# A change to a kernel

A Trainium2 kernel in raw Bass. Each change is traced through the code before it is run; then its result is given, and at the end why.

## The inputs

From the reference program:

~~~python
D_MODEL = 1024
BATCH = 1
SEQ = 1024
DEPTH = 1
N_MIXERS = 2
MLSTM_HEADS = 4
MLSTM_DK = 128
MLSTM_DV = D_MODEL // MLSTM_HEADS
MLSTM_CHUNK = 128
QK_WIDTH = MLSTM_HEADS * MLSTM_DK
V_WIDTH = MLSTM_HEADS * MLSTM_DV
N_GATE_COLS = 4 * MLSTM_HEADS
MLSTM_IN_WIDTH = 2 * QK_WIDTH + 2 * V_WIDTH + N_GATE_COLS
FORGET_BIAS = 3.0
POOL_WINDOWS = (2, 4, 8, 16)
POOL_GROUPS = len(POOL_WINDOWS)
POOL_GROUP_WIDTH = D_MODEL // POOL_GROUPS
D_FF = 4 * D_MODEL
PLE_DIM = 256
N_MLSTM_LAYERS = (DEPTH + N_MIXERS - 1) // N_MIXERS
N_POOL_LAYERS = DEPTH // N_MIXERS
EPS = 1e-6
RWKV_HEADS = 8
RWKV_HEAD_DIM = 64
RWKV_WIDTH = RWKV_HEADS * RWKV_HEAD_DIM
DECAY_LORA = 64
ICLR_LORA = 64
GN_EPS = 64e-5
ATT_HEADS = 8
ATT_HEAD_DIM = 64
ATT_WIDTH = ATT_HEADS * ATT_HEAD_DIM
KV_LATENT = 128
IDX_HEADS = 8
IDX_HEAD_DIM = 64
TOPK_MAX = 256
Q_BLOCK = 128
NUM_BUCKETS = 32
MAX_DISTANCE = 128
NORM_EPS = 1e-6
N_SHIFT = 3 * RWKV_WIDTH + DECAY_LORA + ICLR_LORA
N_IN = sum(COL_SIZES)
def setup_inputs(seed=0):
    out = dict(first_inputs(seed))
    for name, value in second_inputs(seed + 1).items():
        if name != "x":
            out[name + "_2"] = value
    return out
def setup_inputs(seed=0):
    import zlib
    import numpy as np
    out = dict(_drawn_inputs(seed))
    spreads = {}
    factors = {'norm_ple': 8.0,
     'ple_gate_b': 8.0,
     'ada_b_2': 5.023,
     'norm_g_2': 4.541,
     'w2_2': 5.173,
     'a0_2': 2.76,
     'k_k_2': 74.681,
     'k_a_2': 3.061,
     'lnx_g_2': 58.431,
     'lnx_b_2': 200.0,
     'kv_norm_g_2': 8.0,
     'w_uk_2': 4.048,
     'rel_bias_2': 23.42}
    for name, (base, spread) in spreads.items():
        noise = np.random.default_rng([zlib.crc32(name.encode()), seed]).standard_normal(out[name].shape)
        drawn = base * np.exp(spread * noise) if base else spread * noise
        out[name] = __import__('jax').numpy.asarray(drawn.astype(out[name].dtype))
    for name, factor in factors.items():
        out[name] = (out[name] * factor).astype(out[name].dtype)
    return out
~~~

## The kernel

This version passes the check below. Parts that the changes do not touch are left out, as marked.

~~~python
import numpy as np
import concourse.bass as bass
from concourse import mybir
from concourse.alu_op_type import AluOpType as ALU
F32 = mybir.dt.float32
F32R = mybir.dt.float32r
ACT = mybir.ActivationFunctionType
AX = mybir.AxisListType.X
P = 128
T = 1024
D = 1024
HALF = 512
# ... lines 13 to 22 left out
RP = 4
RL = 64
LEVELS = 6
GN_EPS = 64e-5
# ... lines 27 to 34 left out
PARAMS = [("norm_mix", 8), ("norm_mlp", 8), ("norm_ple", 8), ("norm_final", 8), ("head_norm", 8),
          ("ple_gate_b", 8), ("c", 8), ("ada_b", 24), ("norm_g", 8), ("mu", 13), ("w0", 4), ("a0", 4),
          ("k_k", 4), ("k_a", 4), ("r_k", 4), ("lnx_g", 4), ("lnx_b", 4), ("kv_norm", 1),
# ... lines 38 to 42 left out
CONSTS = [("ident", 128), ("ones", 128), ("head_ones", 128), ("causal", 128), ("mask_fwd", 128),
          ("mask_bwd", 128), ("mask_ra", 128), ("levels", LEVELS * RL), ("level0t", RL),
          ("eye2", RL)]
# ... lines 46 to 55 left out
def constant_tile():
# ... lines 57 to 61 left out
    put("ident", (i == j).astype(np.float32))
    put("ones", np.ones((P, P), np.float32))
    put("head_ones", (i // RL == j // RL).astype(np.float32))
# ... lines 65 to 67 left out
    il, t = i % RL, np.arange(RL)[None, :]
# ... lines 69 to 110 left out
class Stream:
    def __init__(self, nc, m, name):
        S = new_semaphore(nc)
# ... lines 114 to 158 left out
    def half_products(self, pe, n, s, hf, tiles):
        m, nc = self.m, self.nc
        for k, (bank, xh, xl, first, final) in enumerate(tiles):
# ... lines 162 to 167 left out
    def multiply(self, pe, units, hi, lo):
        def unit(n, s):
# ... lines 170 to 174 left out
        with pe.Fori(0, units // 2) as i:
            for s in range(2):
                unit(i * 2 + s, s)
        if units % 2:
            unit(units - 1, 0)
    def drain(self, eng, hf, units, take, credit=2, per_unit=None):
# ... lines 181 to 220 left out
        S = new_semaphore(nc)
# ... lines 222 to 243 left out
    def half_product(self, pe, n, bank, hf, hi, lo, taken, before, ready=None):
# ... lines 245 to 258 left out
def load_scan_rows(sp, m, d, c, q):
    src = m.d["scan_rows"][q, scan_row(d, c):scan_row(d, c) + MH].rearrange("r t -> (r t)")
    sp.dma_start(m.tmp[:, 2 * q + d, :], src.partition_broadcast(P)).then_inc(m.rows_loaded[q][d], 16)
def mlstm_front(nc, m):
    S = new_semaphore(nc)
# ... lines 264 to 269 left out
    summed, variance, rooted, inverse = S("in_summed"), S("in_variance"), S("in_rooted"), S("in_inverse")
# ... lines 271 to 283 left out
    gates = m.tmp[0:16, 0:2, :]
    rows = [m.tmp[0:64, n, 0:256] for n in range(8)]
# ... lines 286 to 303 left out
    with nc.Block() as block:
# ... lines 305 to 361 left out
        def _(pe):
            def turn_values(n):
                pe.wait_ge(taken, 2 * n + 2)
                for hf in range(2):
                    if n > V1:
                        pe.wait_ge(v_copied, 2 * (n - V1) + hf - 1)
                    for c in range(4):
                        last = nc.tensor.transpose(m.ps[:, 6 + hf, c * P:(c + 1) * P],
                                                   m.chunk(VSLOT + n % 4, slice(hf * HALF + c * P, hf * HALF + (c + 1) * P)), m.const("ident"))
                    last.then_inc(v_turned, 1)
            def turn_keys(c):
# ... lines 373 to 376 left out
                for h in range(MH):
                    last = nc.tensor.transpose(m.ps[:, 6 + c % 2, h * P:(h + 1) * P],
                                               m.chunk(QK + MH + h, slice(c * L, (c + 1) * L)), m.const("ident"))
# ... lines 380 to 388 left out
            for n in range(2, FRONT):
                for hf in range(2):
                    j = 2 * n + hf
                    st.half_product(pe, n, bank(n, hf), hf, XF, XR, taken, j - BANKS + 1)
                    if n == 2:
# ... lines 394 to 396 left out
                        nc.tensor.matmul(m.ps[:, 6 + hf, :], m.const("ones"), even[:, half(hf)], start=True, stop=True
                                         ).then_inc(summed, 1)
# ... lines 399 to 406 left out
                if n == 11:
                    pe.wait_ge(v_copied, 16)
                    pe.wait_ge(exp_ready, 4)
                    for q, r in enumerate((g, w, em)):
                        nc.tensor.transpose(m.ps[:, 6, 64 * q:64 * q + 64], r, m.const("ident")[0:64, 0:64]
                                            ).then_inc(turned, 1)
        @block.scalar
        def _(act):
# ... lines 415 to 431 left out
            for hf in range(2):
                act.wait_ge(variance, hf + 1)
                nc.scalar.activation(m.rmix[:, half(hf)], m.rmix[:, half(hf)], ACT.Sqrt).then_inc(rooted, 1)
# ... lines 435 to 463 left out
        def _(pool):
# ... lines 465 to 475 left out
            for n in range(2, FRONT):
                if n + 2 < FRONT:
                    st.lo(pool, n + 2)
                if n == 4:
                    nc.gpsimd.memset(m.values[:, :, :, DV:DV + 1], 1.0).then_inc(zeroed, 1)
                    pool.wait_ge(summed, 2)
# ... lines 482 to 484 left out
        def _(dve):
# ... lines 486 to 503 left out
            for hf in range(2):
                dve.wait_ge(summed, hf + 1)
                nc.vector.tensor_scalar(m.rmix[:, half(hf)], m.ps[:, 6 + hf, :], 1.0 / D, EPS, ALU.mult, ALU.add).then_inc(variance, 1)
            for hf in range(2):
                dve.wait_ge(rooted, hf + 1)
                nc.vector.reciprocal(m.rmix[:, half(hf)], m.rmix[:, half(hf)]).then_inc(inverse, 1)
                dve.wait_ge(inverse, hf + 1)
# ... lines 511 to 517 left out
            for n in range(1, FRONT):
# ... lines 519 to 560 left out
                if n == 12:
                    dve.wait_ge(turned, 3)
                    nc.vector.tensor_copy(m.gcols[:], m.ps[:, 6, 0:192].rearrange("p (a b) -> p a b", a=3)
# ... lines 564 to 568 left out
def mlstm_scan(nc, m):
# ... lines 570 to 572 left out
    mxb = [m.tmp[:, d, :] for d in range(2)]
    qi = [m.tmp[:, 2 + d, :] for d in range(2)]
    arg = [m.tmp[:, 4 + d, :] for d in range(2)]
    prob = [m.tmp[:, 6 + d, :] for d in range(2)]
# ... lines 577 to 581 left out
    S = new_semaphore(nc)
# ... lines 583 to 602 left out
    with nc.Block() as block:
# ... lines 604 to 621 left out
        def _(pool):
            for u, (d, c, s) in enumerate(units):
# ... lines 624 to 626 left out
                mask = m.const("mask_bwd" if d else "mask_fwd").unsqueeze(1).to_broadcast([P, MH, L])
# ... lines 628 to 636 left out
        def _(act):
            def decays(u):
# ... lines 639 to 641 left out
                for h in range(MH):
                    a = arg[d][:, h * L:(h + 1) * L]
                    ins = nc.scalar.activation(a, a, ACT.Exp, bias=m.gcols[:, 0, r + h:r + h + 1], scale=-1.0)
# ... lines 645 to 651 left out
            for u, (d, c, s) in enumerate(units):
# ... lines 653 to 656 left out
                for h in range(MH):
                    r = scan_row(d, c) + h
                    ins = nc.scalar.mul(wv[d][:, h, :], m.values[:, c, h, :], m.gcols[:, 1, r:r + 1])
# ... lines 660 to 666 left out
        def _(pe):
# ... lines 668 to 683 left out
            for u, (d, c, s) in enumerate(units):
# ... lines 685 to 704 left out
        def _(dve):
# ... lines 706 to 713 left out
            def normalizers(u):
# ... lines 715 to 719 left out
                nc.vector.scalar_tensor_tensor(x, norm, 1.0, m.gcols[:, 2, r:r + MH], ALU.mult, ALU.max).then_inc(den_step, 1)
# ... lines 721 to 723 left out
                nc.vector.reciprocal(x, x).then_inc(den_ready, 1)
# ... lines 725 to 768 left out
def block_one_tail(nc, m):
    S = new_semaphore(nc)
# ... lines 771 to 781 left out
    summed, variance, rooted, inverse = S("norm_summed"), S("norm_variance"), S("norm_rooted"), S("norm_inverse")
# ... lines 783 to 797 left out
    R = [m.tmp[:, hf, :] for hf in range(2)]
    sq = [m.tmp[:, 2 + q, :] for q in range(2)]
    S1 = [m.tmp[:, 4 + hf, :] for hf in range(2)]
    S2 = [m.tmp[:, 6 + hf, :] for hf in range(2)]
# ... lines 802 to 805 left out
    ss = m.gcols[:, 0, 0:NC * MH]
    hot, relb, brow = m.xtra[0:32, 0:NDIST], m.xtra[0:32, NDIST:NDIST + AH], m.xtra[0:AH, HALF:HALF + NDIST]
    ckv_r = [m.tmp[:, 2 + hf, :] for hf in range(2)]
# ... lines 809 to 822 left out
    with nc.Block() as block:
        @block.sync
        def _(sp):
# ... lines 826 to 834 left out
            def after_attention_unit(i):
# ... lines 836 to 847 left out
                elif i == 10:
                    sp.wait_ge(bias_stored, 16)
                    sp.dma_start(m.d["bias_copies"], m.d["bias_rows"].unsqueeze(1).to_broadcast([AH, P, NDIST])
# ... lines 851 to 882 left out
        def _(pe):
# ... lines 884 to 889 left out
            def token_sums(bank, tile):
                return nc.tensor.matmul(m.ps[:, bank, :], m.const("ones"), tile, start=True, stop=True)
            def turn_heads(f):
                for hf in range(2):
# ... lines 894 to 897 left out
                    for c in range(4):
                        last = nc.tensor.transpose(m.ps[:, 4 + q % 4, c * P:(c + 1) * P],
                                                   m.chunk(HS + 4 * hf + c, slice(f * P, (f + 1) * P)), m.const("ident"))
# ... lines 901 to 921 left out
            for g in range(FF_GROUPS):
                for q in range(KT):
                    n = M0 + g * G + q
                    if g == 0 and q == 0:
                        st.half_product(pe, n, 0, 0, NH_T, NL_T, taken, 2 * n - 3, tiles_ready(n_lo, 0))
                        for hf in range(2):
                            pe.wait_ge(x_added, 2 * KT - 3 + hf)
                            token_sums(4 + hf, S1[hf]).then_inc(summed, 1)
# ... lines 930 to 932 left out
                for q in range(KT):
                    n = M0 + g * G + KT + q
                    full(n, HH_T, HL_T, (lambda hf, g=g: tiles_ready(hid_lo, hf, g * G)) if q == 0 else None)
                    if g == 2 and q == 0:
                        pe.wait_ge(ada_added, PIECES)
                        for c in range(3 * KT):
                            last = nc.tensor.matmul(m.ps[:, 6, c:c + 1], acc[:, c * P:(c + 1) * P], m.const("ones")[:, 0:1],
# ... lines 940 to 958 left out
            for i in range(2 * KT):
# ... lines 960 to 963 left out
                if i == 1:
                    for h in range(2):
                        pe.wait_ge(x2_added, 2 * KT - 3 + h)
                        token_sums(6 + h, S1[h]).then_inc(summed, 1)
# ... lines 968 to 974 left out
            def turn(bank, chunk, hf, done):
                for t in range(4):
                    last = nc.tensor.transpose(m.ps[:, bank, t * P:(t + 1) * P],
                                               m.chunk(chunk, slice(hf * HALF + t * P, hf * HALF + (t + 1) * P)), m.const("ident"))
# ... lines 979 to 990 left out
            def after_unit(i):
                hf, u = divmod(i, NA)
                if u == 2:
                    pe.wait_ge(ckv_squared, hf + 1)
                    nc.tensor.matmul(m.ps[:, 4, :], m.const("ones"), ckv_r[hf], start=True, stop=True).then_inc(ckv_summed, 1)
# ... lines 996 to 1021 left out
        def _(act):
            def square_and_round(j, before, squared, added, done, gain):
# ... lines 1024 to 1029 left out
                nc.scalar.activation(sq[hf] if k else S1[hf], x, ACT.Square).then_inc(squared, 1)
            def root(tile, ready, count, done):
                act.wait_ge(ready, count)
                nc.scalar.activation(tile, tile, ACT.Sqrt).then_inc(done, 1)
# ... lines 1034 to 1051 left out
            for n in range(W0):
# ... lines 1053 to 1056 left out
                if n == 2:
                    act.wait_ge(h_steps, 1)
                    nc.scalar.activation(ss, ss, ACT.Sqrt).then_inc(h_rooted, 1)
# ... lines 1060 to 1070 left out
            for hf in range(2):
                root(R[hf], variance, hf + 1, rooted)
# ... lines 1073 to 1109 left out
            for h in range(2):
                root(R[h], variance, 3 + h, rooted)
# ... lines 1112 to 1151 left out
        def _(pool):
            def add_square(j, before, squared, added):
                k, hf = divmod(j - before, 2)
                if k:
                    pool.wait_ge(squared, 2 * k + hf + 1)
# ... lines 1157 to 1212 left out
        def _(dve):
# ... lines 1214 to 1218 left out
            def token_factor(base, bank, added):
                for hf in range(2):
                    dve.wait_ge(summed, base + hf + 1)
                    nc.vector.tensor_scalar(R[hf], m.ps[:, bank + hf, :], 1.0 / D, EPS, ALU.mult, ALU.add).then_inc(variance, 1)
                for hf in range(2):
                    dve.wait_ge(rooted, base + hf + 1)
                    nc.vector.reciprocal(R[hf], R[hf]).then_inc(inverse, 1)
                dve.wait_ge(inverse, base + 2)
# ... lines 1227 to 1243 left out
            for n in range(W0):
# ... lines 1245 to 1252 left out
                if n == 2:
                    dve.wait_ge(h_rooted, 1)
                    nc.vector.reciprocal(ss, ss).then_inc(h_steps, 1)
                    dve.wait_ge(h_steps, 2)
                if n in (2, 3):
                    for c in range(4 * n - 8, 4 * n - 4):
                        hc = m.chunk(HS + c).rearrange("p (h v) -> p h v", h=MH)
                        nc.vector.tensor_tensor(hc, hc, ss[:, c * MH:(c + 1) * MH].unsqueeze(2).to_broadcast([P, MH, DV]),
# ... lines 1261 to 1352 left out
            def join_inverse(hf):
                for q, tile in enumerate((S2[hf], S1[hf])):
                    dve.wait_ge(j_rooted, 2 * hf + q + 1)
                    nc.vector.reciprocal(tile, tile).then_inc(j_inverse, 1)
# ... lines 1357 to 1368 left out
            def latent_steps(hf, u):
# ... lines 1370 to 1372 left out
                if u == 4:
                    dve.wait_ge(ckv_rooted, hf + 1)
                    nc.vector.reciprocal(ckv_r[hf], ckv_r[hf]).then_inc(ckv_inverse, 1)
# ... lines 1376 to 1445 left out
def index_scores(nc, m):
    S = new_semaphore(nc)
# ... lines 1448 to 1450 left out
    with nc.Block() as block:
# ... lines 1452 to 1477 left out
        def _(act):
            for i, (b, h) in enumerate(units):
# ... lines 1480 to 1488 left out
        def _(dve):
            for i, (b, h) in enumerate(units):
# ... lines 1491 to 1499 left out
                if h == AH - 1:
                    dve.wait_ge(relu_used, i + 1)
                    nc.vector.tensor_tensor(acc[:, n - P:n], acc[:, n - P:n], m.const("causal"), ALU.add).then_inc(masked, 1)
# ... lines 1503 to 1506 left out
HN_ORDER = [12] + [n for p in range(RP) for n in [4 + p, p, 8 + p] + OTHERS[5 * p:5 * p + 5]] + OTHERS[5 * RP:]
# ... lines 1508 to 1514 left out
def select_and_project(nc, m):
    S = new_semaphore(nc)
# ... lines 1517 to 1520 left out
    kk_raw, squared, summed, clamped, rooted = S("kk_raw"), S("kk_squared"), S("kk_summed"), S("kk_clamped"), S("kk_rooted")
    inverse, kk_ready, factor_ready, neg_ready = S("kk_inverse"), S("kk_ready"), S("key_factor"), S("rate_negated")
# ... lines 1523 to 1530 left out
    top8 = m.gcols[:, 0, 0:8]
# ... lines 1532 to 1537 left out
    LONG = 14 * RL
# ... lines 1539 to 1542 left out
    def mixed(unit):
        n = HN_ORDER.index(unit)
        return mixes.index(n) + 1, [R, K, V, LO][unit // 4]
    def key_mix(p):
        return 3 * p + 2
    with nc.Block() as block:
# ... lines 1549 to 1585 left out
        def _(pool):
# ... lines 1587 to 1591 left out
            for j in range(HALVES):
# ... lines 1593 to 1613 left out
                if p is not None:
                    pool.wait_ge(e2_ready, p + 1)
                    nc.gpsimd.tensor_tensor(R, R, X, ALU.mult).then_inc(r_ready, 1)
                    nc.gpsimd.tensor_copy(m.pl[:, p, :], X[:, RL - 1:T:RL]).then_inc(ends_ready, 1)
# ... lines 1618 to 1622 left out
        def _(pe):
# ... lines 1624 to 1632 left out
            def head_sums(done):
                for hf in range(2):
                    nc.tensor.matmul(m.ps[:, 4 + hf, :], m.const("head_ones"), X[:, half(hf)], start=True, stop=True
                                     ).then_inc(done, 1)
            for j in range(HALVES):
                st.half_product(pe, j // 2, j % 4, j % 2, NH, NL, taken, j - 3)
                p = group_at(j, 1)
                if p is not None:
                    lora(p, 1)
                    pe.wait_ge(squared, p + 1)
                    if p:
                        pe.wait_ge(bonus_out, 2 * p)
                    head_sums(summed)
# ... lines 1646 to 1654 left out
        def _(act):
            def drain_mixed(j):
                n, hf = divmod(j, 2)
                unit = HN_ORDER[n]
                q, dst = mixed(unit)
                if q == 1:
                    act.wait_ge(consts_ready, 3)
                else:
                    act.wait_ge(shifted, q - 1)
                    if unit % 4:
                        act.wait_ge([r_stored, rk_stored, bonus_stored][unit // 4], 16 * (unit % 4))
                nc.scalar.mul(dst[:, half(hf)], m.ps[:, j % 4, :], rest_mu[:, unit:unit + 1]).then_inc(mixed_raw, 1)
                nc.scalar.mul(S1[:, 1 + hf * HALF:1 + (hf + 1) * HALF], m.ps[:, j % 4, :], m.par("mu", unit)).then_inc(taken, 1)
            def drain_plain(j):
# ... lines 1669 to 1672 left out
                nc.scalar.activation(m.tmp[:, i % 2, :], m.ps[:, j % 4, :], HN_FUNCS[HN_ORDER[n]]).then_inc(taken, 1)
                act.wait_ge(taken, j + 1)
                act.dma_start(m.d["hn_out"][HN_ORDER[n], hf], m.tmp[:, i % 2, :]).then_inc(stored[i % 2], 16)
# ... lines 1676 to 1680 left out
            for j in range(HALVES):
# ... lines 1682 to 1693 left out
                if p is not None:
# ... lines 1695 to 1699 left out
                    nc.scalar.activation(X, KK, ACT.Square).then_inc(squared, 1)
# ... lines 1701 to 1706 left out
                if p is not None:
                    act.wait_ge(clamped, 2 * (p + 1))
                    nc.scalar.activation(X, X, ACT.Sqrt).then_inc(rooted, 1)
# ... lines 1710 to 1738 left out
        def _(dve):
            def clamp(p):
                for hf in range(2):
                    dve.wait_ge(summed, 2 * p + hf + 1)
                    nc.vector.tensor_scalar(X[:, half(hf)], m.ps[:, 4 + hf, :], 1e-24, None, ALU.max).then_inc(clamped, 1)
            def normalize_keys(p):
                dve.wait_ge(rooted, p + 1)
                for hf in range(2):
                    nc.vector.reciprocal(X[:, half(hf)], X[:, half(hf)]).then_inc(inverse, 1)
                dve.wait_ge(inverse, 2 * (p + 1))
# ... lines 1749 to 1765 left out
            nc.vector.memset(keep[:, 0:LONG:RL], 0.0).then_inc(keep_ready, 1)
# ... lines 1767 to 1788 left out
def sparse_attention(nc, m):
    S = new_semaphore(nc)
# ... lines 1791 to 1810 left out
    with nc.Block() as block:
        @block.sync
        def _(sp):
            for g, dst in enumerate((RK, RV, RB)):
# ... lines 1815 to 1825 left out
        def _(pe):
# ... lines 1827 to 1836 left out
            def turn(u):
# ... lines 1838 to 1843 left out
                for kb in range(b + 1):
                    last = nc.tensor.transpose(m.ps[:, 4 + kb // 4, (kb % 4) * P:(kb % 4 + 1) * P],
                                               s[u % 3][:, kb * P:(kb + 1) * P], m.const("ident"))
# ... lines 1847 to 1867 left out
            def turn_outputs(b):
                pe.wait_ge(o_scaled, b + 1)
                pe.wait_ge(olat_ready, min(AH * (b + 1) + 1, len(units)))
                for q in range(4):
                    last = nc.tensor.transpose(m.ps[:, 6, q * P:(q + 1) * P], otok[:, q * P:(q + 1) * P], m.const("ident"))
                last.then_inc(o_turned, 1)
            N = len(units)
            scores(0)
            for u in range(N + 3):
                if u + 1 < N:
                    scores(u + 1)
                if u < N:
# ... lines 1880 to 1882 left out
                if 1 <= u <= N:
                    values(u - 1)
                if 2 <= u < N + 2:
                    output(u - 2)
        @block.scalar
        def _(act):
# ... lines 1889 to 1904 left out
            for u, (b, h) in enumerate(units):
# ... lines 1906 to 1919 left out
        def _(pool):
            for b in range(NB):
# ... lines 1922 to 1928 left out
                nc.gpsimd.tensor_tensor(bsel[b % 2][:, :, 256 - w:], bwin[:, :, 256 - w:],
                                        sel[:, n - w:n].unsqueeze(1).to_broadcast([P, AH, w]), ALU.add).then_inc(biased, 1)
        @block.vector
        def _(dve):
# ... lines 1933 to 1935 left out
            nc.vector.tensor_scalar(sel0[:, P:2 * P], m.const("causal"), -1.0, DROP, ALU.is_lt, ALU.mult).then_inc(sel_ready, 1)
# ... lines 1937 to 1961 left out
            def scale(b):
                dve.wait_ge(exp_ready, AH * (b + 1))
                rec.done(nc.vector.reciprocal(recip, sums[b % 2]))
# ... lines 1965 to 1967 left out
                nc.vector.tensor_tensor(otok.rearrange("p (h d) -> p h d", h=AH),
                                        m.ps[:, 7, :].rearrange("p (h d) -> p h d", h=AH),
                                        recip.unsqueeze(2).to_broadcast([P, AH, 64]), ALU.mult).then_inc(o_scaled, 1)
# ... lines 1971 to 1982 left out
def rwkv_scan(nc, m):
    S = new_semaphore(nc)
# ... lines 1985 to 2003 left out
    eye = m.const("eye2")
# ... lines 2005 to 2010 left out
    def cell(p):
        return slice(p * RL, p * RL + RL)
    def keys(c, p, hh):
        return m.chunk((RB, RK)[c % 2] + p, slice(c // 2 * P + 64 * hh, c // 2 * P + 64 * hh + 64))
    def values(c, p, hh, rows=slice(None)):
# ... lines 2016 to 2023 left out
    def chunk_cols(c):
        return slice(RL * c, RL * c + RL)
    groups = [(p, par) for p in range(RP) for par in range(2)]
    z_loaded, gb_loaded, attn_gated, attn_hi, attn_lo = S("attn_z_loaded"), S("gb_loaded"), S("attn_gated"), S("attn_hi"), S("attn_lo")
    with nc.Block() as block:
# ... lines 2029 to 2041 left out
        def _(pe):
            def chunk_products(i):
                for par in range(2):
# ... lines 2045 to 2047 left out
                    for p in range(RP):
                        for q, g in enumerate((RB, RK)):
# ... lines 2050 to 2054 left out
            def turn(i):
                A, B = banks(i)
                for par in range(2):
                    pe.wait_ge(mats_masked, 4 * i + par + 1)
                    for p in range(RP):
                        for q, g in enumerate((RB, RK)):
                            last = nc.tensor.matmul(m.ps[tile64(par ^ q), A + par, p * P:(p + 1) * P],
                                                    m.chunk(g + p, chunk_cols(2 * i + par)), m.const("ident"),
# ... lines 2063 to 2065 left out
                for g, at in ((RA, 0), (RV, 256)):
                    for p, par in groups:
                        for hh in range(2):
                            o = tile64(par ^ hh if g == RA else 1 - par)
                            last = nc.tensor.matmul(m.ps[o, B + hh, at + p * RL:at + (p + 1) * RL],
# ... lines 2071 to 2086 left out
            def level(i, l):
# ... lines 2088 to 2099 left out
                for hh in range(2):
# ... lines 2101 to 2104 left out
                    for p in range(RP):
                        for q in (1, 0) if l < LEVELS - 1 else (1,):
                            for par in range(2):
# ... lines 2108 to 2110 left out
                                last = nc.tensor.matmul(m.ps[tile64(par) if q == 0 else o, bank, at + p * RL:at + (p + 1) * RL],
# ... lines 2112 to 2191 left out
        def _(pool):
            nc.gpsimd.memset(st, 0.0).then_inc(zero_state, 1)
            lv = m.const("level0t").unsqueeze(1).to_broadcast([P, RP, RL])
            for i in range(NPAIR):
# ... lines 2196 to 2199 left out
                for n, (par, hh) in enumerate(((0, 0), (0, 1), (1, 0), (1, 1))):
# ... lines 2201 to 2207 left out
                nc.gpsimd.tensor_tensor(invt.rearrange("p (a b) -> p a b", b=RL), x0.rearrange("p (a b) -> p a b", b=RL),
                                        eye.unsqueeze(1).to_broadcast([P, 2 * RP, RL]), ALU.add).then_inc(invt_ready, 1)
# ... lines 2210 to 2257 left out
        def _(dve):
            def by_pair(ap):
                return ap.rearrange("p (a x) -> p a x", a=RP)
            def by_head(ap):
                return ap.rearrange("p (a b) -> p a b", b=RL)
            def mask_products(i):
                ra = m.const("mask_ra").unsqueeze(1).to_broadcast([P, RP, P])
                for n, (par, hh) in enumerate(((0, 0), (0, 1), (1, 0), (1, 1))):
# ... lines 2266 to 2268 left out
            def first_inverse(i):
                for h in range(2):
                    dve.wait_ge(y1, 2 * LEVELS * i + h + 1)
                    nc.vector.tensor_tensor(by_head(inv[:, 256 * h:256 * h + 256]), by_head(m.ps[:, rows_bank(i, h), 0:256]),
                                            eye.unsqueeze(1).to_broadcast([P, RP, RL]), ALU.add).then_inc(first_rows, 1)
            def mask_level(i, l):
                lv = m.const("levels")[:, l * RL:(l + 1) * RL].unsqueeze(1).to_broadcast([P, RP, RL])
                for h in range(2):
                    dve.wait_ge(y1, 2 * (LEVELS * i + l) + h + 1)
                    nc.vector.tensor_tensor(by_head(y1s[:, 256 * h:256 * h + 256]), by_head(m.ps[:, rows_bank(i, h), 0:256]), lv, ALU.mult
                                            ).then_inc(y1_masked, 1)
            def grow(i, l):
                q = 0 if l < LEVELS - 1 else 1
                for h in range(2):
                    dve.wait_ge(ty, 2 * (GROWS * i + l - 1) + h + 1)
                    x = both[:, q:2, 256 * h:256 * h + 256]
                    if h == 0:
                        y = m.ps[:, 3 - rows_bank(i, 0), 256 * q:512].rearrange("p (q x) -> p q x", q=2 - q)
                    else:
                        y = m.ps[:, 1:3, 0:256] if l < LEVELS - 1 else m.ps[:, 3 - rows_bank(i, 1):4 - rows_bank(i, 1), 0:256]
                    nc.vector.tensor_tensor(x, x, y, ALU.add).then_inc(t_grown, 1)
            def add_u(c):
                i, r = c // 2, tile64(c % 2)
                dve.wait_ge(uv_copied, 2 * i + 2)
                dve.wait_ge(u_ready, c + 1)
                nc.vector.tensor_tensor(all_values(c, r), m.ps[r, 4:6, 0:256].rearrange("r b (a x) -> r b a x", a=RP),
                                        heads(uv[:, i % 2, :])[r], ALU.add).then_inc(u_added, 1)
            def add_state_and_output(c):
                dve.wait_ge(s_ready, c + 1)
                nc.vector.tensor_tensor(st, st, by_pair(m.ps[:, 7, 0:256]), ALU.add).then_inc(s_added, 1)
                dve.wait_ge(s_added, c + 1)
                nc.vector.tensor_tensor(st, st, m.pl[:, :, c:c + 1].to_broadcast([P, RP, RL]), ALU.mult
                                        ).then_inc(s_scaled, 1)
                dve.wait_ge(y_ready, c + 1)
                dve.wait_ge(rs_copied, c + 1)
                y = m.chunk(RC, chunk_cols(c), n=RP)
                nc.vector.tensor_tensor(y, y, by_pair(m.ps[:, 6, 256:512]), ALU.add).then_inc(y_added, 1)
            dve.wait_ge(zero_state, 1)
            for i in range(NPAIR):
                mask_products(i)
                if i:
                    add_u(2 * i - 2)
                first_inverse(i)
                if i:
                    add_state_and_output(2 * i - 2)
                mask_level(i, 1)
                grow(i, 1)
                if i:
                    add_u(2 * i - 1)
                mask_level(i, 2)
                grow(i, 2)
                if i:
                    add_state_and_output(2 * i - 1)
                for l in range(3, LEVELS):
                    mask_level(i, l)
                    grow(i, l)
            for c in (2 * NPAIR - 2, 2 * NPAIR - 1):
                add_u(c)
                add_state_and_output(c)
F_GA, F_X, F_Z, F_BONUS, F_HI = 0, 8, 12, 8, 20
GB_AT = [24, 25, 26, 27, 32, 33, 34, 35]
MERGED_HI = [28, 29, 30, 31, 36, 37, 38, 39]
YB_LO, YB_HI = 28, 36
Z_AT = 32
PASS = KT // 2
FINISH_HALVES = [4] * (2 * PASS) + [1] * (2 * KT)
def load_projected(sp, m, n, chunk, loaded):
    sp.dma_start(m.chunk(chunk).rearrange("p (h t) -> p h t", h=2), m.d["hn_out"][n].rearrange("h p t -> p h t")
                 ).then_inc(loaded, 16)
def finish_weights(m, n):
    if n < 2 * PASS:
        return m.d["w_pab"][1 - n // PASS][n % PASS]
    return m.d["w_o"][(n - 2 * PASS) % KT]
def finish_outputs(nc, m, out):
    S = new_semaphore(nc)
    st = m.finish
    JA, JO = 4 * PASS, 8 * PASS
    N = 2 * RP
    unit = [divmod(n, 2) for n in range(N)]
    bonus_loaded, z_loaded, ga_loaded = [S(f"bonus_loaded{p}") for p in range(RP)], S("z_loaded"), [S(f"ga_loaded{k}") for k in range(KT)]
    x_loaded = [S(f"residual_loaded{k}") for k in range(KT)]
    meaned, centred, squared, summed, var, rooted = [S("gn_" + x) for x in ("mean", "centred", "squared", "summed", "var", "rooted")]
    inverse, normed, bonus_ready, gn_sum, gn_gated = S("gn_inverse"), S("gn_normed"), S("bonus_biased"), S("gn_bonus_added"), S("gn_gated")
    y_hi, y_lo = S("rwkv_hi"), S("rwkv_lo")
    taken, merged, m_hi, m_lo = S("finish_bank_taken"), S("merged"), S("merged_hi"), S("merged_lo")
# ... lines 2354 to 2360 stand in the diff
    def rwkv(p, hf):
        return m.chunk(RC + p, half(hf))
    def pair_product(pe, j, n, out_chunk, hf, hi, lo, ready=None):
        s, nn = n % SLOTS, out_chunk % 2
        pe.wait_ge(st.lo_ready, n + 1)
# ... lines 2366 to 2372 stand in the diff
            w = slice((nn * 4 + k) * P, (nn * 4 + k + 1) * P)
            o = m.ps[:, j % 8, :]
            nc.tensor.matmul(o, m.hi4[:, s, w], m.rounded(hi + k, half(hf)), start=(k == 0), stop=False)
            nc.tensor.matmul(o, m.hi4[:, s, w], m.rounded(lo + k, half(hf)), start=False, stop=False)
            last = nc.tensor.matmul(o, m.lo4[:, s, w], m.rounded(hi + k, half(hf)), start=False, stop=(k == 3))
        last.then_inc(st.products, 1)
    with nc.Block() as block:
        @block.sync
        def _(sp):
            for p in range(RP):
                for hf in range(2):
                    sp.dma_start(m.chunk(F_BONUS + p, half(hf)), m.d["bonus"][2 * p + hf]).then_inc(bonus_loaded[p], 16)
            st.load(sp, 2, finish_weights(m, 2))
            st.load(sp, 3, finish_weights(m, 3))
            for k in range(4):
                load_projected(sp, m, 13 + k, F_Z + k, z_loaded)
            sp.wait_ge(summed, N)
            for k in range(KT):
                load_projected(sp, m, 21 + k, F_GA + k, ga_loaded[k])
            for n in range(SLOTS, 2 * PASS):
                st.load(sp, n, finish_weights(m, n))
            sp.wait_ge(gn_gated, N)
            for k in range(KT):
                sp.dma_start(m.chunk(F_X + k), m.d["residual"][k]).then_inc(x_loaded[k], 16)
            for n in range(2 * PASS, st.units):
                st.load(sp, n, finish_weights(m, n))
            for hf in range(2):
                for k in range(KT):
                    sp.wait_ge(o_scaled, hf * KT + k + 1)
                    sp.dma_start(out[k][:, half(hf)], m.chunk(F_X + k, half(hf))).then_inc(o_stored, 16)
            sp.wait_ge(o_stored, 16 * 2 * KT)
        @block.tensor
        def _(pe):
            for n, (p, hf) in enumerate(unit):
# ... lines 2407 to 2413 stand in the diff
                    pair_product(pe, j, c // 2, c, hf, YB_HI, YB_LO)
            for c in range(KT):
                for hf in range(2):
                    j = JA + 2 * c + hf
                    pair_product(pe, j, PASS + c // 2, c, hf, F_HI, RC,
                                 (lambda k: pe.wait_ge(y_lo, 2 * k + hf + 1)) if c == 0 else None)
            def last_sums(hf):
                pe.wait_ge(o_added, (KT - 1) * (hf + 1))
                nc.tensor.matmul(m.ps[:, 4 + hf, :], m.const("ones"), S1[hf], start=True, stop=True).then_inc(o_summed, 1)
            for i in range(2 * KT):
                hf, u = divmod(i, KT)
                n, j = 2 * PASS + i, JO + i
                pe.wait_ge(st.lo_ready, n + 1)
                pe.wait_ge(taken, j - 3 if i >= 4 else j - 7)
                for k in range(KT):
                    if i == 0 or i == KT:
                        pe.wait_ge(m_lo, 2 * k + hf + 1)
                    w, o, s = slice(k * P, (k + 1) * P), m.ps[:, j % 4, :], n % SLOTS
                    hi, lo = MERGED_HI[k], GB_AT[k]
                    nc.tensor.matmul(o, m.hi4[:, s, w], m.rounded(hi, half(hf)), start=(k == 0), stop=False)
                    nc.tensor.matmul(o, m.hi4[:, s, w], m.rounded(lo, half(hf)), start=False, stop=False)
                    last = nc.tensor.matmul(o, m.lo4[:, s, w], m.rounded(hi, half(hf)), start=False, stop=(k == KT - 1))
                last.then_inc(st.products, 1)
                if i == KT + 1:
                    pe.wait_ge(taken, JO)
                    last_sums(0)
            last_sums(1)
        @block.scalar
        def _(act):
            def bonus_bias(p):
                act.wait_ge(bonus_loaded[p], 32)
                b = m.chunk(F_BONUS + p)
                nc.scalar.activation(b, b, ACT.Identity, bias=m.par("lnx_b", p)).then_inc(bonus_ready, 1)
            def rounded_rwkv(n):
                p, hf = unit[n]
                act.wait_ge(gn_gated, n + 1)
                nc.scalar.copy(m.rounded(F_HI + p, half(hf)), rwkv(p, hf)).then_inc(y_hi, 1)
            def rounded_merged(c):
                for hf in range(2):
                    act.wait_ge(merged, 2 * c + hf + 1)
                    nc.scalar.copy(m.rounded(MERGED_HI[c], half(hf)), m.chunk(GB_AT[c], half(hf))).then_inc(m_hi, 1)
            def square_out(i):
                hf, u = divmod(i, KT)
                act.wait_ge(taken, JO + i + 1)
                before = (KT - 1) * hf + max(u - 2, 0)
                if u and before:
                    act.wait_ge(o_added, before)
                nc.scalar.activation(osq[u % 2] if u else S1[hf], m.chunk(F_X + u, half(hf)), ACT.Square).then_inc(o_squared, 1)
            def last_root(hf):
                act.wait_ge(o_var, hf + 1)
                nc.scalar.activation(R[hf], R[hf], ACT.Sqrt).then_inc(o_rooted, 1)
            st.hi(act, 0)
            for n, (p, hf) in enumerate(unit):
# ... lines 2467 to 2475 stand in the diff
            st.hi(act, 3)
            for n in range(N):
                rounded_rwkv(n)
                if n % 2 and 4 + n // 2 < 6:
                    st.hi(act, 4 + n // 2)
            for c in range(KT):
                if c < 2:
                    st.hi(act, PASS + 2 + c)
                if c:
                    rounded_merged(c - 1)
                if c in (4, 5):
                    st.hi(act, 2 * PASS + c - 4)
            rounded_merged(KT - 1)
            st.hi(act, 2 * PASS + 2)
            st.hi(act, 2 * PASS + 3)
            for i in range(2 * KT):
                if i + 4 < 2 * KT:
                    st.hi(act, 2 * PASS + i + 4)
                square_out(i)
                if i == KT + 3:
                    last_root(0)
            last_root(1)
        @block.gpsimd
        def _(pool):
            def add_bonus(n):
                p, hf = unit[n]
                pool.wait_ge(normed, n + 1)
                pool.wait_ge(bonus_ready, p + 1)
                nc.gpsimd.tensor_tensor(rwkv(p, hf), rwkv(p, hf), m.chunk(F_BONUS + p, half(hf)), ALU.add).then_inc(gn_sum, 1)
            def gate_rwkv(n):
                p, hf = unit[n]
                pool.wait_ge(gn_sum, n + 1)
                if n == 0:
                    pool.wait_ge(z_loaded, 64)
                nc.gpsimd.tensor_tensor(rwkv(p, hf), rwkv(p, hf), m.chunk(F_Z + p, half(hf)), ALU.mult).then_inc(gn_gated, 1)
            def add_merged(c):
                for hf in range(2):
                    pool.wait_ge(taken, JA + 2 * c + hf + 1)
                    g = m.chunk(GB_AT[c], half(hf))
                    nc.gpsimd.tensor_tensor(g, g, m.chunk(F_GA + c, half(hf)), ALU.add).then_inc(merged, 1)
            def add_square(i):
                hf, u = divmod(i, KT)
                if u:
                    pool.wait_ge(o_squared, i + 1)
                    if u > 1:
                        pool.wait_ge(o_added, (KT - 1) * hf + u - 1)
                    nc.gpsimd.tensor_tensor(S1[hf], S1[hf], osq[u % 2], ALU.add).then_inc(o_added, 1)
            st.lo(pool, 0)
            st.lo(pool, 1)
            st.lo(pool, 2)
            st.lo(pool, 3)
            for n in range(N):
                add_bonus(n)
                gate_rwkv(n)
                if n % 2 and 4 + n // 2 < 6:
                    st.lo(pool, 4 + n // 2)
            for c in range(KT):
                if c < 2:
                    st.lo(pool, PASS + 2 + c)
                if c:
                    add_merged(c - 1)
                if c in (4, 5):
                    st.lo(pool, 2 * PASS + c - 4)
            add_merged(KT - 1)
            st.lo(pool, 2 * PASS + 2)
            st.lo(pool, 2 * PASS + 3)
            for i in range(2 * KT):
                if i + 4 < 2 * KT:
                    st.lo(pool, 2 * PASS + i + 4)
                add_square(i)
        @block.vector
        def _(dve):
            def take_attention(j):
                c, hf = divmod(j, 2)
                g = m.chunk(GB_AT[c], half(hf))
                dve.wait_ge(st.products, j + 1)
                nc.vector.tensor_tensor(g, m.ps[:, j % 8, :], g, ALU.mult).then_inc(taken, 1)
            def rest_of_rwkv(n):
                p, hf = unit[n]
                dve.wait_ge(y_hi, n + 1)
                nc.vector.tensor_tensor(m.rounded(RC + p, half(hf)), rwkv(p, hf), m.rounded(F_HI + p, half(hf)).bitcast(F32),
                                        ALU.subtract).then_inc(y_lo, 1)
            def rest_of_merged(c):
                for hf in range(2):
                    dve.wait_ge(m_hi, 2 * c + hf + 1)
                    g = m.chunk(GB_AT[c], half(hf))
                    nc.vector.tensor_tensor(m.rounded(GB_AT[c], half(hf)), g, m.rounded(MERGED_HI[c], half(hf)).bitcast(F32),
                                            ALU.subtract).then_inc(m_lo, 1)
            for n, (p, hf) in enumerate(unit):
# ... lines 2565 to 2590 stand in the diff
                    j = JA + 2 * c + hf
                    g = m.chunk(F_GA + c, half(hf))
                    dve.wait_ge(st.products, j + 1)
                    nc.vector.tensor_tensor(g, m.ps[:, j % 8, :], g, ALU.mult).then_inc(taken, 1)
                if c >= 2:
                    rest_of_merged(c - 2)
            rest_of_merged(KT - 2)
            rest_of_merged(KT - 1)
            def last_variance(hf):
                dve.wait_ge(o_summed, hf + 1)
                nc.vector.tensor_scalar(R[hf], m.ps[:, 4 + hf, :], 1.0 / D, EPS, ALU.mult, ALU.add).then_inc(o_var, 1)
            def last_inverse(hf):
                dve.wait_ge(o_rooted, hf + 1)
                nc.vector.reciprocal(R[hf], R[hf]).then_inc(o_inverse, 1)
                dve.wait_ge(o_inverse, hf + 1)
            def scaled(hf, k):
                x = m.chunk(F_X + k, half(hf))
                nc.vector.scalar_tensor_tensor(x, x, m.par("final_g", k), R[hf], ALU.mult, ALU.mult).then_inc(o_scaled, 1)
            for i in range(2 * KT):
                hf, u = divmod(i, KT)
                j = JO + i
                x = m.chunk(F_X + u, half(hf))
                if hf == 0:
                    dve.wait_ge(x_loaded[u], 16)
                dve.wait_ge(st.products, j + 1)
                nc.vector.scalar_tensor_tensor(x, m.ps[:, j % 4, :], m.mod[:, 16 + u:17 + u], x, ALU.mult, ALU.add).then_inc(taken, 1)
                if i == KT + 2:
                    last_variance(0)
                if i == KT + 3:
                    last_inverse(0)
                if i > KT + 3:
                    for k in range(2 * (i - KT - 4), 2 * (i - KT - 3)):
                        scaled(0, k)
            last_variance(1)
            last_inverse(1)
            for k in range(KT):
                scaled(1, k)
INPUTS = [("xT", (KT, P, T)), ("pT", (2, P, T)), ("params", (P, NPARAM)), ("consts", (P, NCONST)),
          ("hot", (32, NDIST)), ("w_in", (25, P, 1024)), ("w_out", (8, P, 1024)), ("w_mlp", (64, P, 1024)),
          ("w_pgate", (8, P, 1024)), ("w_ple", (8, P, 256)), ("w_ada", (KT, P, 3 * D)),
          ("w_att", (10, P, 1024)), ("w_hn", (HN_UNITS, P, 1024)), ("w_pab", (2, PASS, P, 1024)),
          ("w_o", (8, P, 1024)), ("w_ukT", (P, 4, P)), ("w_uv", (P, 512)), ("w_lora", (RP, P, 2 * P)),
          ("rel_bias", (32, AH))]
SCRATCH = [("gates", (4, NC, MH, L)), ("ends", (64, 2)), ("mprev", (64,)), ("scan_rows", (2, 64, L)),
           ("decay", (64,)), ("bias_rows", (AH, NDIST)), ("bias_copies", (AH, P, NDIST)), ("bonus", (8, P, HALF)), ("residual", (KT, P, T)),
           ("hn_out", (HN_UNITS, 2, P, HALF)), ("scan_in", (5 * RP, P, T))]
def build(nc, stop=None):
    m = Mem()
    m.d = {}
    for name, shape in INPUTS:
        m.d[name] = nc.dram_tensor(name, list(shape), F32, kind="ExternalInput").ap()
    for name, shape in SCRATCH:
        m.d[name] = nc.dram_tensor("scratch_" + name, list(shape), F32).ap()
    out = nc.dram_tensor("out", [KT, P, T], F32, kind="ExternalOutput").ap()
    def sb(name, shape):
        return nc.alloc_sbuf_tensor(name, shape, F32)
    def rounded(name, shape, offset):
        return nc.alloc_sbuf_tensor_at(name, shape, F32R, offset=offset)
    sb("pad", [P, -(nc.sbuf_base // 4) % 8 + 8])
    at = nc.sbuf_base
    m.wbuf = sb("wbuf", [P, 2 * SLOTS, 1024])
    regions = [sb(f"region{q}", [P, 8, T]) for q in range(5)]
    regions_r = [rounded(f"region{q}_rounded", [P, 8, T], at + 4 * (2 * SLOTS + 8 * q) * 1024) for q in range(5)]
    m.w_hi = rounded("weights_hi", [P, 2, 1024], at + 4 * 2048)
    m.w_lo = rounded("weights_lo", [P, 2, 1024], at + 4 * 4096)
    m.lo4 = rounded("weights_lo_in_place", [P, SLOTS, 1024], at)
    m.hi4 = rounded("weights_hi_by_slot", [P, SLOTS, 1024], at + 4 * SLOTS * 1024)
    def view(stores):
        def chunk(c, cols=slice(None), rows=slice(None), n=None, plus=None):
            store, k = stores[c // 8], c % 8
            if n is not None:
                return store[rows, k:k + n, cols]
            return store[rows, k if plus is None else plus + k, cols]
        return chunk
    m.chunk, m.rounded = view(regions), view(regions_r)
    m.tmp = sb("tmp", [P, 8, HALF])
    m.xtra = sb("xtra", [P, 3 * HALF])
    m.rmix = m.xtra[:, 0:T]
    m.params = sb("par", [P, NPARAM])
    m.consts = sb("con", [P, NCONST])
    m.gcols = sb("gcols", [P, 3, 64])
# ... lines 2672 to 2675 left out
    m.ps = nc.alloc_psum_tensor("ps", [P, 8, HALF], F32)
# ... lines 2677 to 2679 left out
    m.tflat = m.tmp[:].rearrange("p a b -> p (a b)")
# ... lines 2681 to 2686 left out
    m.const = lambda name: m.consts[:, CCOL[name]:CCOL[name] + dict(CONSTS)[name]]
    m.par = lambda name, k: m.params[:, PCOL[name] + k:PCOL[name] + k + 1]
# ... lines 2689 to 2713 left out
def layout(inp):
# ... lines 2715 to 2725 left out
    src = {"norm_mix": "norm_mix", "norm_mlp": "norm_mlp", "norm_ple": "norm_ple", "norm_final": "norm_final",
           "head_norm": "mlstm_head_norm", "ple_gate_b": "ple_gate_b", "c": "c_2", "ada_b": "ada_b_2",
           "norm_g": "norm_g_2", "mu": "shift_mu_2", "w0": "w0_2", "a0": "a0_2", "k_k": "k_k_2", "k_a": "k_a_2",
           "r_k": "r_k_2", "lnx_g": "lnx_g_2", "lnx_b": "lnx_b_2", "kv_norm": "kv_norm_g_2", "final_g": "final_g_2"}
    par = np.zeros((P, NPARAM), np.float32)
# ... lines 2731 to 2768 left out
~~~

## The check

Each version is built for the chip and then run in the instruction-level simulator with its race detector on. The run must end, and the outputs must be finite and agree with the reference within bounds. A version can fail by a data race, a semaphore race, a deadlock, NaN or inf, wrong values, a read of memory that it has not written, or a refusal by the build. The simulator fills memory that was never written with NaN and refuses most reads of bytes that still belong to an earlier tile.

## Change 1, to the kernel above

~~~diff
--- before.py
+++ after.py
@@ -2354,7 +2354,8 @@
     o_squared, o_added, o_summed, o_var, o_rooted = S("out_squared"), S("out_square_added"), S("out_summed"), S("out_variance"), S("out_rooted")
     o_inverse, o_scaled, o_stored = S("out_inverse"), S("out_scaled"), S("out_stored")
     gsq = [m.chunk(F_GA + n // 2, half(n % 2)) for n in range(N)]
-    rt = [m.tmp[:, n, :] for n in range(N)]
+    gn_stat, gn_spread = m.gcols[:, 0, 0:8 * N], S("gn_spread")
+    heads_of = m.const("head_ones")[:, 0:P:RL]
     osq = [m.tmp[:, q, :] for q in range(2)]
     S1 = [m.tmp[:, 2 + hf, :] for hf in range(2)]
     R = [m.tmp[:, 4 + hf, :] for hf in range(2)]
@@ -2366,7 +2367,7 @@
         if j >= 8:
             pe.wait_ge(taken, j - 7)
         else:
-            pe.wait_ge(var, N)
+            pe.wait_ge(normed, j + 1)
         for k in range(4):
             if ready is not None:
                 ready(k)
@@ -2407,7 +2408,19 @@
                 nc.tensor.matmul(m.ps[:, n, :], m.const("head_ones"), rwkv(p, hf), start=True, stop=True).then_inc(meaned, 1)
             for n in range(N):
                 pe.wait_ge(squared, n + 1)
-                nc.tensor.matmul(m.ps[:, n, :], m.const("head_ones"), gsq[n], start=True, stop=True).then_inc(summed, 1)
+                for t in range(4):
+                    last = nc.tensor.matmul(m.ps[:, 0, 8 * n + 2 * t:8 * n + 2 * t + 2], gsq[n][:, t * P:(t + 1) * P], heads_of,
+                                            start=True, stop=True)
+                last.then_inc(summed, 1)
+            pe.wait_ge(inverse, 1)
+            for n in range(N):
+                for t in range(4):
+                    for hh in range(2):
+                        col = 8 * n + 2 * t + hh
+                        last = nc.tensor.matmul(m.ps[64 * hh:64 * hh + 64, n, t * P:(t + 1) * P],
+                                                gn_stat[:, col:col + 1].to_broadcast([P, RL]), m.const("ident"),
+                                                start=True, stop=True)
+                last.then_inc(gn_spread, 1)
             for c in range(KT):
                 for hf in range(2):
                     j = 2 * c + hf
@@ -2467,9 +2480,8 @@
                 act.wait_ge(centred, n + 1)
                 nc.scalar.activation(gsq[n], rwkv(p, hf), ACT.Square).then_inc(squared, 1)
             st.hi(act, 1)
-            for n in range(N):
-                act.wait_ge(var, n + 1)
-                nc.scalar.activation(rt[n], rt[n], ACT.Sqrt).then_inc(rooted, 1)
+            act.wait_ge(var, 1)
+            nc.scalar.activation(gn_stat, gn_stat, ACT.Sqrt).then_inc(rooted, 1)
             for p in range(RP):
                 bonus_bias(p)
             st.hi(act, 2)
@@ -2565,26 +2577,18 @@
                 dve.wait_ge(meaned, n + 1)
                 nc.vector.scalar_tensor_tensor(rwkv(p, hf), m.ps[:, n, :], -1.0 / RL, rwkv(p, hf), ALU.mult, ALU.add
                                                ).then_inc(centred, 1)
+            dve.wait_ge(summed, N)
+            nc.vector.tensor_scalar(gn_stat, m.ps[:, 0, 0:8 * N], 1.0 / RL, GN_EPS, ALU.mult, ALU.add).then_inc(var, 1)
+            dve.wait_ge(rooted, 1)
+            nc.vector.reciprocal(gn_stat, gn_stat).then_inc(inverse, 1)
+            for n, (p, hf) in enumerate(unit):
+                dve.wait_ge(gn_spread, n + 1)
+                nc.vector.scalar_tensor_tensor(rwkv(p, hf), rwkv(p, hf), m.par("lnx_g", p), m.ps[:, n, :], ALU.mult, ALU.mult
+                                               ).then_inc(normed, 1)
             for n in range(N):
-                dve.wait_ge(summed, n + 1)
-                nc.vector.tensor_scalar(rt[n], m.ps[:, n, :], 1.0 / RL, GN_EPS, ALU.mult, ALU.add).then_inc(var, 1)
-            dve.wait_ge(squared, N)
-            for n, (p, hf) in enumerate(unit):
-                dve.wait_ge(rooted, n + 1)
-                nc.vector.reciprocal(rt[n], rt[n]).then_inc(inverse, 1)
-                dve.wait_ge(inverse, n + 1)
-                nc.vector.scalar_tensor_tensor(rwkv(p, hf), rwkv(p, hf), m.par("lnx_g", p), rt[n], ALU.mult, ALU.mult
-                                               ).then_inc(normed, 1)
-                if n >= 2:
-                    take_attention(2 * n - 4)
-                    take_attention(2 * n - 3)
-                    rest_of_rwkv(n - 2)
-            take_attention(2 * N - 4)
-            take_attention(2 * N - 3)
-            rest_of_rwkv(N - 2)
-            take_attention(2 * N - 2)
-            take_attention(2 * N - 1)
-            rest_of_rwkv(N - 1)
+                take_attention(2 * n)
+                take_attention(2 * n + 1)
+                rest_of_rwkv(n)
             for c in range(KT):
                 dve.wait_ge(ga_loaded[c], 16)
                 for hf in range(2):
~~~

### Trace

1. The hunks in order.
   - Setup: `rt` (eight tiles of `m.tmp`) goes. In come `gn_stat = m.gcols[:, 0, 0:64]`, semaphore `gn_spread`, and `heads_of`, columns 0 and 64 of `head_ones`.
   - `pair_product`: for j < 8 the wait `var, N` becomes `normed, j + 1`.
   - PE: each variance sum becomes four [128,2] products into bank 0. After `inverse`, 64 products spread `gn_stat` over banks 0 to 7.
   - ACT: eight Sqrts become one, on `gn_stat`, behind `var` 1.
   - DVE: one `tensor_scalar`, one reciprocal, eight multiplies reading PSUM, then eight rounds of `take_attention` twice and `rest_of_rwkv`. The waits removed are `squared, N`, each `summed, n + 1`, each `rooted, n + 1` and each `inverse, n + 1`.

2. Shapes of the new sums. The stationary operand is `gsq[n][:, t * P:(t + 1) * P]`, [128,128]; the moving one is `heads_of`, [128,2]. Since a matmul computes lhsT.T @ rhs, the output is [128 tokens, 2]: token i, head hh gets the sum over p of gsq[p, tP+i] * head_ones[p, 64hh]. `head_ones` is (i // RL == j // RL), so column 0 selects partitions 0-63 and column 64 selects 64-127. Columns: n=0,t=0 writes 0:2; n=3,t=2 writes 28:30; n=7,t=3 writes 62:64. The 64 columns are disjoint and all written, exactly what `m.ps[:, 0, 0:8 * N]` reads.

3. Do the repeated `start=True` matmuls in bank 0 damage each other? The Trainium skill's PSUM page says the flag clears written bits over the bank and the touched quadrants, not the data, and a single complete product never accumulates. Each is `start=True, stop=True`, so earlier columns keep their values.

4. Is bank 0 free when the first sum lands? PE waits `squared` 1. ACT's square 0 waited `centred` 1, and that increment belongs to the DVE instruction that read `m.ps[:, 0, :]`. The mean of unit 0 is therefore consumed. For n=3, PE writes bank 0 while DVE may still be centring banks above it: different banks. DVE next reads bank 0 only after `summed` N=8, incremented by the last of each four; PE matmuls complete in program order, so 8 covers all 32.

5. Does `gsq` stay intact? SP waits `summed, N` before loading into F_GA chunks 0 to 7, where `gsq` lives in chunks 0 to 3. The count still ends at 8 and the eighth comes after the last read. Closed.

6. The statistic chain: DVE writes `gn_stat` (+`var` 1); ACT waits 1, Sqrt in place (+`rooted` 1); DVE waits 1, reciprocal in place (+`inverse` 1); PE waits 1. Every read follows a completion wait. `gcols` is [P,3,64], so 0:64 fits, and all 64 are written before the Sqrt. Earlier users of that row (`ss`, `top8`) sit in earlier Blocks. The allocation of `m.mod` is left out; nothing printed places it in `gcols`.

7. Spread operands. lhsT is one column broadcast to [128,64], rhs is `ident` [128,128], output [64,128]. Element (r, x) is the sum over k of stat[k]*ident[k,x] = stat[x], same on 64 rows. The column 8n+2t+hh matches step 2, and the target is partitions 64hh and columns tP. Unit 0: cols 0,1 to bank 0, 0:128; unit 7, t=3: cols 62,63 to bank 7, 384:512. All 128 x 512 of each bank are filled. K is 128 and output starts are 0 and 64, legal column positions; `turn` in `rwkv_scan` likewise sends a 128-row product to a 64-partition output. The stationary step of 0 falls in the skill's stated weight-column range, though that range concerns fast weight load. The identity is finite, as are the reciprocals (variance plus 64e-5), so no 0*inf arises.

8. May the spread overwrite the banks? Bank 0: the last DVE read was the `tensor_scalar`, ahead of `inverse` through `var` and `rooted`. Bank 7: read by centring of unit 7, ahead of `squared` 8, which PE waited for. The two halves of a bank are different column tiles with one row tile, not the colliding pair the skill warns of.

9. The removed `dve.wait_ge(squared, N)` guarded the write of `rwkv(p, hf)` against ACT's square reading it and against DVE's own centring. Is the replacement enough? DVE waits `summed` 8; PE raised that after waiting `squared` 8; ACT raised that after its reads and after `centred` 8. The transitive chain orders both hazards. The multiply waits `gn_spread` n+1, attached to the last of unit n's eight products. It has one PSUM input, `m.ps[:, n, :]`, the other tensor being SBUF, so it is legal.

10. Can a product overwrite a bank before the multiply reads it? Product j=0 goes to bank 0 and waits `normed` 1; j=5 waits 6; j=7 waits 8. Each matches the reader of bank j. j=8 waits `taken` 1, which is the read of product 0 in bank 0; j=15 waits 8.

11. Is there a cycle? DVE finishes all eight multiplies before any take, and these need only `gn_spread`, which PE issues before products. PE products 0 to 7 need `normed` only and weights. DVE then takes 0,1 and waits `y_hi` 1, needing `gn_gated` 1, `gn_sum` 1, `normed` 1: available. Middle, n=4: `y_hi` 5 lies behind ACT's `st.hi(4)` and `st.hi(5)`. Reuse of slots 0 and 1 needs at most products 0 to 7, none of which needs `taken`. At n=7, takes 14 and 15 need products 15 and 16, which need `taken` 7 and 8. Second pass j=16 needs `taken` 9 and `y_lo` up to 8, supplied by the loop. The bodies of `st.load`, `st.hi` and `st.lo` are left out, but their calls do not move.

12. Leftovers of the old counts: `var`, `rooted` and `inverse` now top out at 1. Their waits are `var, 1`, `rooted, 1`, `inverse, 1`; the old `var, N` is replaced. `normed` still reaches 8 for the pool. Tiles `osq`, `S1`, `R` lose a prior user in `m.tmp`, which removes hazards only. The total of semaphores cannot be formed from the print; growth is one.

13. Forecast: a pass. The riskiest new access is the overwrite of bank j by attention product j while the multiply may still read the spread factor there; `pe.wait_ge(normed, j + 1)` closes it. The remaining doubt is the builder's treatment of a step-0 stationary operand.

Verdict before the run: it passes the check (chance of passing: 88 in 100).

### Result

The version passed the check. It also gave the right result on a Trainium2 chip.

## Why change 1 passed

A near version deadlocked:

~~~text
DeadlockException: Deadlock detected!
simulate(): machine quiescent with 54 timeline(s) still parked — deadlock:
  core 0 I-22486: parked on SemWait { wait: SyncWait { sync_type: semaphore, id: 179, ant_name: Some("finish_half_products"), wait_mode: sem_ge_imm, wait_value: Some(8), wait_reg: None }, receive_overhead_ns: 0 }
  core 0 I-22752: parked on SemWait { wait: SyncWait { sync_type: semaphore, id: 240, ant_name: Some("gn_normed"), wait_mode: sem_ge_imm, wait_value: Some(6), wait_reg: None }, receive_overhead_ns: 29 }
[cut]
~~~

From that version to this one:

~~~diff
--- before.py
+++ after.py
@@ -2586,14 +2586,8 @@
                 nc.vector.scalar_tensor_tensor(rwkv(p, hf), rwkv(p, hf), m.par("lnx_g", p), m.ps[:, n, :], ALU.mult, ALU.mult
                                                ).then_inc(normed, 1)
-                if n >= 2:
-                    take_attention(2 * n - 4)
-                    take_attention(2 * n - 3)
-                    rest_of_rwkv(n - 2)
-            take_attention(2 * N - 4)
-            take_attention(2 * N - 3)
-            rest_of_rwkv(N - 2)
-            take_attention(2 * N - 2)
-            take_attention(2 * N - 1)
-            rest_of_rwkv(N - 1)
+            for n in range(N):
+                take_attention(2 * n)
+                take_attention(2 * n + 1)
+                rest_of_rwkv(n)
             for c in range(KT):
                 dve.wait_ge(ga_loaded[c], 16)
~~~

The easiest place to break is the shared PSUM banks. The PE now waits `pe.wait_ge(normed, j + 1)` before product j, since the normalizing multiply of unit j reads bank j. So a product depends on a DVE multiply, while `take_attention(j)` waits `st.products, j + 1`.

The near version kept the takes inside the multiply loop. By the code, n = 2 takes products 0 and 1 (`normed` 2 suffices), and n = 3 takes 2 and 3 (`normed` 4). At n = 4, `normed` is 5, but `take_attention(5)` needs six products. Product 5 waits `normed` 6, raised only by the multiply of n = 5, which stands behind that take on the same engine. That is the cycle.

The message shows a wait on `gn_normed` 6, which matches product 5. The message names no engine, and pool's `add_bonus(5)` waits on the same value. The wait on `finish_half_products` 8 is likely part of the slot reuse for unit 5, whose deciding lines are left out.

In this version all eight multiplies precede `for n in range(N):` with the takes, and they need only `gn_spread`, which the PE issues before any product. So `normed` reaches 8 and the cycle cannot form. The overwrite of bank j stays ordered by the `normed` wait.

The trace in hindsight. The forecast was right. Step 11 decided it: "DVE finishes all eight multiplies before any take", together with step 10 on bank reuse.

One detail in step 11 is false: "j=16 needs `taken` 9 and `y_lo` up to 8". Product 16 has hf = 0, so its `y_lo` wait reaches 2*3+0+1 = 7; 8 belongs to product 17. The finding is unaffected.

The result settles the doubt about the step-0 stationary operand: it built, passed, and gave the right result on the chip. It also bears out the `st.load`, `st.hi` and `st.lo` bodies and the `m.mod` placement, which steps 11 and 6 left open.

To carry over. When a PSUM bank's guard is moved onto a later DVE instruction, compare, trip by trip, the count the PE's product waits for with the count DVE has raised before it waits for that product.
